# A change to a kernel

A Trainium2 kernel in raw Bass for eight cores. Each change is traced through the code before it is run; then its result is given, and at the end why.

## The inputs

From the reference program:

~~~python
D_MODEL = 1024
BATCH = 1
SEQ = 1024
DEPTH = 1
HEAD_DIM = 64
N_Q_HEADS = 8
N_KV_HEADS = 2
Q_PER_KV = N_Q_HEADS // N_KV_HEADS
ATTN_WIDTH = N_Q_HEADS * HEAD_DIM
KV_WIDTH = N_KV_HEADS * HEAD_DIM
WINDOW = 128
BLOCK = 128
ROPE_THETA = 500000.0
ROT_DIM = HEAD_DIM // 4
POOL_WINDOWS = (2, 4, 8, 16)
N_POOL_GROUPS = len(POOL_WINDOWS)
POOL_WIDTH = D_MODEL - ATTN_WIDTH
POOL_GROUP_WIDTH = POOL_WIDTH // N_POOL_GROUPS
MIX_WIDTH = ATTN_WIDTH + POOL_WIDTH
IN_PROJ_WIDTH = ATTN_WIDTH + 2 * KV_WIDTH + POOL_WIDTH
D_FF = 2816
FFN_RESIDUAL_WEIGHT = 0.5
LN_EPS = 1e-5
DEEPNORM_ALPHA = (2.0 * DEPTH) ** 0.25
DEEPNORM_BETA = (8.0 * DEPTH) ** -0.25
N_SUBLAYERS = 3
ADA_WIDTH = 3 * N_SUBLAYERS * D_MODEL
NEG_INF = -1e30
kernel_name = "hymba_swa_sink_multiscale_pool_macaron_deepnorm_adaln"
_drawn_inputs = setup_inputs
def setup_inputs(seed: int = 0) -> dict:
    key = jax.random.key(seed)
    ks = jax.random.split(key, 24)
    L, D = DEPTH, D_MODEL
    def nrm(k, shape, scale):
        return jax.random.normal(k, shape, jnp.float32) * scale
    v_cols = jnp.ones((IN_PROJ_WIDTH,), jnp.float32).at[
        ATTN_WIDTH + KV_WIDTH:ATTN_WIDTH + 2 * KV_WIDTH].set(DEEPNORM_BETA)
    return {
        "x": nrm(ks[0], (BATCH, SEQ, D), 1.0),
        "c": nrm(ks[1], (BATCH, D), 1.0),
        "w_ada": nrm(ks[2], (L, D, ADA_WIDTH), 0.1 * D ** -0.5),
        "b_ada": nrm(ks[3], (L, ADA_WIDTH), 0.01),
        "ffn1_w1": nrm(ks[4], (L, D, D_FF), D ** -0.5),
        "ffn1_w3": nrm(ks[5], (L, D, D_FF), D ** -0.5),
        "ffn1_w2": nrm(ks[6], (L, D_FF, D), DEEPNORM_BETA * D_FF ** -0.5),
        "ln1_g": 1.0 + nrm(ks[7], (L, D), 0.05),
        "ln1_b": nrm(ks[8], (L, D), 0.05),
        "w_in": nrm(ks[9], (L, D, IN_PROJ_WIDTH), D ** -0.5) * v_cols,
        "b_in": nrm(ks[10], (L, IN_PROJ_WIDTH), 0.01),
        "attn_sinks": nrm(ks[11], (L, N_Q_HEADS), 0.5),
        "w_pool": nrm(ks[12], (L, N_POOL_GROUPS, POOL_GROUP_WIDTH, POOL_GROUP_WIDTH), POOL_GROUP_WIDTH ** -0.5),
        "pool_scale": 1.0 + nrm(ks[13], (L, POOL_WIDTH), 0.1),
        "w_out": nrm(ks[14], (L, MIX_WIDTH, D), DEEPNORM_BETA * MIX_WIDTH ** -0.5),
        "b_out": nrm(ks[15], (L, D), 0.01),
        "ln2_g": 1.0 + nrm(ks[16], (L, D), 0.05),
        "ln2_b": nrm(ks[17], (L, D), 0.05),
        "ffn2_w1": nrm(ks[18], (L, D, D_FF), D ** -0.5),
        "ffn2_w3": nrm(ks[19], (L, D, D_FF), D ** -0.5),
        "ffn2_w2": nrm(ks[20], (L, D_FF, D), DEEPNORM_BETA * D_FF ** -0.5),
        "ln3_g": 1.0 + nrm(ks[21], (L, D), 0.05),
        "ln3_b": nrm(ks[22], (L, D), 0.05),
    }
def setup_inputs(seed=0):
    import zlib
    import numpy as np
    out = dict(_drawn_inputs(seed))
    spreads = {}
    factors = {'b_ada': 8.0, 'b_in': 21.408, 'attn_sinks': 30.059, 'b_out': 7.036}
    for name, (base, spread) in spreads.items():
        noise = np.random.default_rng([zlib.crc32(name.encode()), seed]).standard_normal(out[name].shape)
        drawn = base * np.exp(spread * noise) if base else spread * noise
        out[name] = __import__('jax').numpy.asarray(drawn.astype(out[name].dtype))
    for name, factor in factors.items():
        out[name] = (out[name] * factor).astype(out[name].dtype)
    return out
~~~

## The kernel

This version passes the check below. Parts that the changes do not touch are left out, as marked.

~~~python
import concourse.bass as bass
from concourse import mybir
from contextlib import ExitStack
NCORES = 8
P = 128
D = 1024
S = 1024
KC = D // P
H = 512
FF = 2816
BLOCKS = FF // (2 * P)
HEAD = 64
NH = 8
PER_KV = 4
IN_W = 1280
WIN = (2, 4, 8, 16)
ALPHA = 2.0 ** 0.25
EPS = 1e-5
PREV, OWN = 0, 1
ZA, ZB, ZC = BLOCKS, BLOCKS + 1, BLOCKS + 2
G0 = BLOCKS + 3
PANELS = G0 + BLOCKS
Z_COLS = {ZA: (0, 512), ZB: (512, 512), ZC: (1024, 256)}
Z_K, Z_V, Z_Q = 0, 128, 512
Z_POOL = (256, 384, 1024, 1152)
Z_PREV_W = 768
GATINGS = [(b, tile) for b in range(BLOCKS - 2) for tile in (PREV, OWN)]
GATINGS += [(b, tile) for tile in (PREV, OWN) for b in (BLOCKS - 2, BLOCKS - 1)]
E2 = len(GATINGS)
FIRST = 2
FRONT = 2 * FIRST
BUSY = range(FIRST, BLOCKS - 2)
GROUPS = H // P
EARLY = 4
SH1, SC1, GT1, SH2, SC2, GT2, SH3, SC3, GT3 = range(9)
LATE = (GT1, SH2, SC2, GT2, SH3, SC3, GT3)
GATES = (GT1, GT2, GT3)
PIECES = EARLY + 2 * len(LATE)
def unit_half(a):
    return LATE[(a - EARLY) // 2], (a - EARLY) % 2
def pieces_of(unit):
    return EARLY + 2 * (LATE.index(unit) + 1)
ADA_AHEAD = {2: (4,), 3: (5,), 4: (6, 7), 5: (8,), 6: (9,), 7: (10, 11), 8: (12,)}
SUMS_IN = {2: 4, 3: 6, 4: 6, 5: 6, 6: 6, 7: 4, 8: 4}
ADA_LAST, ADA_MIX, ADA_END = 13, (14, 15), (16, 17)
def sums_in(b):
    before, through = (sum(n for x, n in SUMS_IN.items() if x < b + y) for y in (0, 1))
    return [(EARLY + n // GROUPS, n % GROUPS) for n in range(before, through)], range(EARLY + before // GROUPS, EARLY + through // GROUPS)
SPREAD_AT = {11: (0, 0), 12: (0, 1)}
def stream():
    order = [("ada", 0), ("ada", 1), ("ada", 2), ("ada", 3), ("w", 0), ("w", 1), ("w2", 0), ("w", 2), ("w2", 1), ("w", 3)]
    for b in range(2, BLOCKS - 1):
        order += [("ada", a) for a in ADA_AHEAD.get(b, ())]
        order += [("w2", b)] + [("w", b + 2)] * (b + 2 < BLOCKS)
    order += [("ada", ADA_LAST), ("w2", BLOCKS - 1), ("w", ZA), ("w", ZB), ("w", ZC)] + [("ada", a) for a in ADA_MIX]
    order += [("wo", 0), ("wo", 1)] + [("w", w) for w in range(G0, G0 + 3)] + [("w2", BLOCKS), ("w2", BLOCKS + 1)]
    order += [("w", G0 + b) for b in range(3, 6)]
    for b in range(2, BLOCKS):
        order += [("w2", BLOCKS + b)] + ([("w", G0 + b + 4)] if b + 4 < BLOCKS else [])
        if b in ADA_END_AT:
            order.append(("ada", ADA_END[ADA_END_AT.index(b)]))
    return order
ADA_END_AT = (3, 6)
ADA_SUMS = ((4, 5), (7, 8))
RAW, HIGH = 6, 2
ORDER = stream()
STREAM = [what for what in ORDER if what[0] != "w2"]
PLACE = {what: n for n, what in enumerate(STREAM)}
QUARTERED = 6
V_BADA, V_G1, V_B1, V_G2, V_B2, V_BOUT, V_PS = 0, 72, 80, 88, 96, 104, 112
NV = 116
T_ID, T_OWN, T_OWN_T, T_PREV_T, T_ROPE, T_FLAG, T_NEG = 0, 128, 256, 384, 512, 576, 577
NT = 578
U1, U2P, U2O, U3 = 0, 8, 12, 16
def above(eng, sem, n):
    if n > 0:
        eng.wait_ge(sem, n)
def layer(nc, t, o_out):
    f32, f32r, u32 = mybir.dt.float32, mybir.dt.float32r, mybir.dt.uint32
    ALU, ACT, AX = mybir.AluOpType, mybir.ActivationFunctionType, mybir.AxisListType
    cur = [(nc.sbuf_base + 31) // 32 * 32]
    def at(name, shape, dtype, offset=None):
        size = 4
        for x in shape[1:]:
            size *= x
        if offset is None:
            offset = cur[0]
            cur[0] += (size + 31) // 32 * 32
        return nc.alloc_sbuf_tensor_at(name, shape, dtype, offset=offset)
    raw_at = cur[0]
    raw = [at(f"raw{s}", [P, KC, H], f32) for s in range(RAW)]
    piece = [at(f"piece{s}", [P, GROUPS, D], f32, raw_at + s * KC * H * 4) for s in range(RAW)]
    low = [at(f"low{s}", [P, KC, H], f32r, raw_at + s * KC * H * 4) for s in range(RAW)]
    high = [at(f"high{s}", [P, KC, H], f32r) for s in range(HIGH)]
    mixed = at("mixed", [P, KC, P], f32, cur[0])
    u_hi = at("u_hi", [P, 2, KC, P], f32r)
    u_lo = at("u_lo", [P, 2, KC, P], f32r)
    h = [at(f"h{i}", [P, D], f32) for i in range(2)]
    tmp = at("tmp", [P, D], f32)
    turned = tmp.rearrange("p (k n) -> p k n", n=P)
    gate = at("gate", [P, D], f32)
    c_row = at("c_row", [P, D], f32)
    c_one = tmp[0:1, :]
    g3_row, b3_row = (piece[(len(STREAM) - RAW) % RAW][:, i] for i in range(2))
    gated = at("gated", [P, 2, 2 * P], f32)
    gt_hi = [at(f"gt_hi{i}", [P, 2, P], f32r) for i in range(2)]
    gt_lo = [at(f"gt_lo{i}", [P, 2, P], f32r) for i in range(2)]
    tables = at("tables", [P, NT], f32)
    vec = at("vec", [P, NV], f32)
    ones = at("ones", [P, P], f32)
    mods = at("mods", [P, 9 * KC], f32)
    coef = at("coef", [P, 3, 2, KC], f32)
    keep = at("keep", [P, 2, 2, KC], f32)
    sinks = at("sinks", [P, 2 * NH], f32)
    stats = at("stats", [P, 18], f32)
    small = at("small", [P, 8 + 2 * 28 + KC], f32)
    warm = small[:, 5:6]
    mean_var, var_eps, half_pow, rstd = small[:, 0:2], small[:, 2:3], small[:, 3:4], small[:, 4:5]
    row_max, neg_max, sink_sh, sink_exp, row_sum, denom, recip = (
        [small[:, 8 + 28 * kv + 4 * i:12 + 28 * kv + 4 * i] for kv in range(2)] for i in range(7))
    neg_sinks = sinks[:, NH:]
    over = cur[0]
    w2_raw = [at(f"w2_raw{s}", [P, 2, D], f32) for s in range(2)]
    w2_lo = [at(f"w2_lo{s}", [P, 2, D], f32r, over + s * 2 * D * 4) for s in range(2)]
    w2_hi = [at(f"w2_hi{s}", [P, 2, D], f32r) for s in range(2)]
    end = cur[0]
    cur[0] = over
    z_own = at("z_own", [P, IN_W], f32)
    z_prev = at("z_prev", [P, Z_PREV_W], f32)
    q_t = at("q_t", [P, PER_KV, P], f32)
    k_t = at("k_t", [P, 2, P], f32)
    probs = at("probs", [P, 2, PER_KV, P], f32)
    pt = at("pt", [P, 2, PER_KV, P], f32)
    diff_t = at("diff_t", [P, 4, P], f32)
    b_in = at("b_in", [P, IN_W], f32)
    window = at("window", [P, 2, 4, P], f32)
    w_pool = at("w_pool", [P, 4, P], f32)
    cur[0] = max(cur[0], end)
    assert cur[0] <= nc.sbuf_usable_end, (cur[0], nc.sbuf_usable_end)
    ident = tables[:, T_ID:T_ID + P]
    z = (z_prev, z_own)
    ctx = ExitStack()
    with ctx:
        ps = ctx.enter_context(nc.psum_tensor("ps", [P, 8, H], f32))
        def sem(name):
            return ctx.enter_context(nc.semaphore(name))
        raw_in = [[sem(f"raw_in{s}_{q}") for q in range(GROUPS)] for s in range(RAW)]
        w2_in = [sem(f"w2_in{s}") for s in range(2)]
        vec_in, c_in, tables_in, x_in, sinks_in, mix_in = (sem(n) for n in ("vec_in", "c_in", "tables_in", "x_in", "sinks_in", "mix_in"))
        ones_ok, c_ok, warm_ok, c_spread = sem("ones_ok"), sem("c_ok"), sem("warm_ok"), sem("c_spread")
        high_ok, low_ok = sem("high_ok"), sem("low_ok")
        w2h_ok, w2l_ok = sem("w2h_ok"), sem("w2l_ok")
        ada_sum, mod_ok, coef_ok = sem("ada_sum"), sem("mod_ok"), sem("coef_ok")
        spread_done, gate_ok = sem("spread_done"), sem("gate_ok")
        x_t, u32_ok, uh_ok, u_ready = sem("x_t"), sem("u32_ok"), sem("uh_ok"), sem("u_ready")
        up_done, silu_ok, g_ok, t_done, gh_ok, gl_ok, down_done = (sem(n) for n in (
            "up_done", "silu_ok", "g_ok", "t_done", "gh_ok", "gl_ok", "down_done"))
        part_done, gated_sum, ln_in, ln_stat, ln_mv, ln_var, ln_rstd, n_ok, nt_done = (sem(n) for n in (
            "part_done", "gated_sum", "ln_in", "ln_stat", "ln_mv", "ln_var", "ln_rstd", "n_ok", "nt_done"))
        z_done, z_ok, rope_part, rope_ok, kt_done, kt_ok, qt_done, qt_ok = (sem(n) for n in (
            "z_done", "z_ok", "rope_part", "rope_ok", "kt_done", "kt_ok", "qt_done", "qt_ok"))
        diff_done, diff_ok, pool_done, pooled_ok = (sem(n) for n in ("diff_done", "diff_ok", "pool_done", "pooled_ok"))
        sink_ok, sc_done, prev_ok, sel_ok, max_ok, neg_ok, sd_ok, exp_ok, den_ok, rec_ok, prob_ok = (sem(n) for n in (
            "sink_ok", "sc_done", "prev_ok", "sel_ok", "max_ok", "neg_ok", "sd_ok", "exp_ok", "den_ok", "rec_ok", "prob_ok"))
        pt_done, pt_ok, pv_done, attn_ok, turned_ok = (sem(n) for n in ("pt_done", "pt_ok", "pv_done", "attn_ok", "turned_ok"))
        res_t, res_ok, keep_ok = sem("res_t"), sem("res_ok"), sem("keep_ok")
        last_in, centred, out_ok, stored = sem("last_in"), sem("centred"), sem("out_ok"), sem("stored")
        UP, TR = 4, 6
        def up_bank(e):
            return UP + (e if e < FRONT else e % 2)
        def tr_bank(e):
            return 2 + e if e < 2 else TR + e % 2
        def tick(w, q):
            return FIRST * q + w + 1 if w < FIRST else 4 * w + q + 1
        halves, parts = (slice(0, H), slice(H, D)), (slice(0, H), slice(H, H + 2 * P), slice(H + 2 * P, D))
        PARTS = [list(zip(cols, banks)) for cols, banks in ((halves, (0, 1)), (halves, (2, 3)), (parts, (4, 5, 1)), (halves, (2, 3)))]
        PARTS_BEFORE = [sum(len(p) for p in PARTS[:l]) for l in range(5)]
        def part_of(cols, bank):
            return ps[:, bank, 0:cols.stop - cols.start]
        NORM_BANKS = ((0, 1), (6, 7), (6, 7), (6, 7))
        RES_BANKS = {1: (6, 7), 2: (0, 1)}
        def step(e):
            if e < E2:
                return 0, GATINGS[e][0], GATINGS[e][1], GATINGS[e][0]
            return 1, e - E2, OWN, G0 + e - E2
        def panel_used(w):
            if w < BLOCKS:
                return up_done, GATINGS.index((w, OWN)) + 1
            if w < G0:
                return z_done, {ZA: 2, ZB: 3, ZC: 5}[w]
            return up_done, E2 + w - G0 + 1
        def down_through(e):
            if e < E2 and GATINGS[e][0] == BLOCKS - 1:
                return part_done, PARTS_BEFORE[GATINGS[e][1] + 1]
            return down_done, e + 1 - sum(b == BLOCKS - 1 for b, _ in GATINGS[:e])
        def w2_used(v):
            return down_through(GATINGS.index((v, OWN)) if v < BLOCKS else E2 + v - BLOCKS)
        def used(n):
            kind, x = STREAM[n]
            return {"w": panel_used(x), "wo": (part_done, PARTS_BEFORE[2] + 1 + 2 * x), "ada": (ada_sum, GROUPS * (x + 1))}[kind]
        def landed(eng, n, q):
            if n < QUARTERED:
                eng.wait_ge(raw_in[n % RAW][q], 16 * (n // RAW + 1))
            else:
                eng.wait_ge(raw_in[n % RAW][0], 16 * (n // RAW + 1))
        def width(w):
            return Z_COLS[w][1] if w in Z_COLS else H
        def low_part(eng, w, q0, q1):
            s = PLACE["w", w] % RAW
            for q in range(q0, q1):
                eng.wait_ge(high_ok, tick(w, q))
                k, n = slice(2 * q, 2 * q + 2), width(w)
                eng.tensor_tensor(low[s][:, k, 0:n], raw[s][:, k, 0:n], high[w % HIGH][:, k, 0:n].bitcast(f32),
                                  ALU.subtract).then_inc(low_ok, 1)
        block = ctx.enter_context(nc.Block())
        @block.sync
        def _(sp):
            def load(n, only=None):
                kind, x = STREAM[n]
                if n >= RAW:
                    sp.wait_ge(*used(n - RAW))
                dst = raw[n % RAW]
                if kind == "ada":
                    dst, src = piece[n % RAW], t["ada"][x]
                elif kind == "wo":
                    src = t["w_out"][x]
                elif x < BLOCKS:
                    src = t["up"][0, x]
                elif x < G0:
                    src = t["w_in"][:, :, Z_COLS[x][0]:Z_COLS[x][0] + Z_COLS[x][1]]
                    dst = dst[:, :, 0:width(x)]
                else:
                    src = t["up"][1, x - G0]
                if n < QUARTERED:
                    for q in range(GROUPS) if only is None else (only,):
                        rows = src.shape[1] // GROUPS
                        part = slice(q * rows, (q + 1) * rows)
                        sp.dma_start(dst[:, part], src[:, part]).then_inc(raw_in[n % RAW][q], 16)
                else:
                    sp.dma_start(dst[:, :, :], src).then_inc(raw_in[n % RAW][0], 16)
            def load_w2(v):
                if v == BLOCKS:
                    sp.wait_ge(pv_done, 2)
                elif v >= 2 and v != BLOCKS + 1:
                    sp.wait_ge(*w2_used(v - 2))
                sp.dma_start(w2_raw[v % 2][:, :, :], t["down"][v // BLOCKS, v % BLOCKS]).then_inc(w2_in[v % 2], 16)
            sp.dma_start(c_one, t["c"]).then_inc(c_in, 16)
            load(PLACE["ada", 0])
            sp.dma_start(vec[:, :], t["vec"]).then_inc(vec_in, 16)
            sp.dma_start(tables[:, :], t["tables"]).then_inc(tables_in, 16)
            for tile in range(2):
                sp.dma_start(h[tile][:, :], t["x_rows"][tile]).then_inc(x_in, 16)
            for q in range(EARLY):
                if q > 0:
                    load(PLACE["ada", q])
                for w in range(FIRST):
                    load(PLACE["w", w], q)
            for kind, x in ORDER[QUARTERED:]:
                if kind == "w2":
                    load_w2(x)
                else:
                    load(PLACE[kind, x])
            for half, cols in enumerate(halves):
                sp.wait_ge(out_ok, half + 1)
                sp.dma_start(o_out[:, cols], h[1][:, cols]).then_inc(stored, 16)
            sp.wait_ge(stored, 32)
        @block.gpsimd
        def _(pool):
            pool.memset(ones[:, :], 1.0).then_inc(ones_ok, 1)
            pool.memset(half_pow, -0.5).then_inc(ones_ok, 1)
            def rows(dst, name, landed):
                pool.dma_start(dst, t[name].broadcast_to([P, t[name].shape[1]])).then_inc(landed, 16)
            pool.wait_ge(ada_sum, EARLY * GROUPS)
            rows(sinks[:, 0:NH], "sinks", sinks_in)
            def power(l):
                pool.wait_ge(ln_var, l + 1)
                pool.tensor_tensor(rstd, var_eps, half_pow, ALU.pow).then_inc(ln_rstd, 1)
            power(0)
            pool.wait_ge(*w2_used(BLOCKS - 1))
            rows(b_in[:, :], "b_in", mix_in)
            pool.dma_start(window[:, :, :, :], t["window"]).then_inc(mix_in, 16)
            pool.dma_start(w_pool[:, :, :], t["w_pool"]).then_inc(mix_in, 16)
            power(1)
            power(2)
            pool.wait_ge(*used(len(STREAM) - RAW))
            rows(g3_row, "ln3_g", last_in)
            rows(b3_row, "ln3_b", last_in)
            power(3)
        @block.tensor
        def _(pe):
            def panel_product(out, w, tile, k0, k1, base=None, per=2, first=False, last=KC - 1):
                hs, ls, n = w % HIGH, PLACE["w", w] % RAW, width(w)
                for k in range(k0, k1):
                    if k % 2 == 0 and first:
                        pe.wait_ge(low_ok, tick(w, k // 2))
                    if base is not None and k % per == 0:
                        pe.wait_ge(u_ready, base + k // per + 1)
                    x_h, x_l = u_hi[:, tile, k], u_lo[:, tile, k]
                    pe.matmul(out, x_h, high[hs][:, k, 0:n], start=(k == 0), stop=False)
                    pe.matmul(out, x_h, low[ls][:, k, 0:n], start=False, stop=False)
                    mm = pe.matmul(out, x_l, high[hs][:, k, 0:n], start=False, stop=(k == last))
                return mm
            def bank(e):
                return ps[:, up_bank(e)]
            def up(e, k0=0, k1=KC, base=None):
                f, i, tile, w = step(e)
                if k0 == 0:
                    pe.wait_ge(g_ok, e - 3 if e < FRONT + 2 else e - 1)
                mm = panel_product(bank(e), w, tile, k0, k1, base, first=tile == PREV or f == 1)
                if k1 == KC:
                    mm.then_inc(up_done, 1)
                    return mm
            def gated_transposes(e):
                pe.wait_ge(g_ok, e + 1)
                if e >= 2:
                    pe.wait_ge(gl_ok, e - 1)
                if e in SPREAD_AT:
                    pe.wait_ge(gate_ok, 2 * SPREAD_AT[e][0] + SPREAD_AT[e][1] + 1)
                for j in range(2):
                    mm = pe.transpose(ps[:, tr_bank(e), j * P:(j + 1) * P], gated[:, e % 2, j * P:(j + 1) * P], ident)
                mm.then_inc(t_done, 1)
            def down(e):
                f, i, tile, w = step(e)
                v = BLOCKS * f + i
                s, last = v % 2, i == BLOCKS - 1
                pe.wait_ge(gl_ok, e + 1)
                pe.wait_ge(w2l_ok, 2 * v + 2)
                for cols, at_bank in PARTS[tile if f == 0 else 3]:
                    out = part_of(cols, at_bank)
                    for j in range(2):
                        pe.matmul(out, gt_hi[e % 2][:, j], w2_hi[s][:, j, cols], start=(i == 0 and j == 0), stop=False)
                        pe.matmul(out, gt_hi[e % 2][:, j], w2_lo[s][:, j, cols], start=False, stop=False)
                        mm = pe.matmul(out, gt_lo[e % 2][:, j], w2_hi[s][:, j, cols], start=False, stop=(last and j == 1))
                    if last:
                        mm.then_inc(part_done, 1)
                if not last:
                    mm.then_inc(down_done, 1)
            def spread(g, half, out):
                unit = GATES[g]
                pe.wait_ge(mod_ok, 2 * (pieces_of(unit) - 1 + half))
                for c in range(KC // 2):
                    k = unit * KC + KC // 2 * half + c
                    mm = pe.transpose(ps[:, out, c * P:(c + 1) * P], mods[:, k:k + 1].broadcast_to([P, P]), ident)
                mm.then_inc(spread_done, 1)
            def norm_transposes(l, tile):
                for k in range(KC):
                    if k % 4 == 0:
                        pe.wait_ge(n_ok, 2 * l + k // 4 + 1)
                    mm = pe.transpose(ps[:, NORM_BANKS[l][k // 4], k % 4 * P:(k % 4 + 1) * P], h[tile][:, k * P:(k + 1) * P], ident)
                    if k % 4 == 3:
                        mm.then_inc(nt_done, 1)
            def residual_transposes(l):
                for half in range(2):
                    pe.wait_ge(turned_ok, 8 * (l - 1) + 4 * half + 4)
                    for c in range(4):
                        mm = pe.transpose(ps[:, RES_BANKS[l][half], c * P:(c + 1) * P], turned[:, 4 * half + c], ident)
                    mm.then_inc(res_t, 1)
            pe.wait_ge(ones_ok, 2)
            pe.wait_ge(c_in, 16)
            for half in range(2):
                mm = pe.matmul(ps[:, TR + half], ones[0:1, :], c_one[:, half * H:(half + 1) * H], start=True, stop=True)
            mm.then_inc(c_spread, 1)
            pe.wait_ge(tables_in, 16)
            pe.wait_ge(x_in, 32)
            for k in range(KC):
                for tile in range(2):
                    n = k % 2 * 2 + tile
                    mm = pe.transpose(ps[:, k // 2, n * P:(n + 1) * P], h[tile][:, k * P:(k + 1) * P], ident)
                if k % 2 == 1:
                    mm.then_inc(x_t, 1)
            for q in range(EARLY):
                for e in range(FRONT):
                    f, i, tile, w = step(e)
                    mm = panel_product(bank(e), w, tile, 2 * q, 2 * q + 2, U1, per=1, first=tile == PREV)
                    if q == EARLY - 1:
                        mm.then_inc(up_done, 1)
            gated_transposes(0)
            gated_transposes(1)
            down(0)
            gated_transposes(2)
            down(1)
            gated_transposes(3)
            up(4)
            down(2)
            up(5, 0, 4)
            gated_transposes(4)
            up(5, 4, KC)
            down(3)
            down(4)
            for e in range(FRONT + 2, E2):
                up(e, 0, 4)
                gated_transposes(e - 1)
                if e in SPREAD_AT:
                    pe.wait_ge(gl_ok, e - 1)
                    spread(*SPREAD_AT[e], TR + e % 2)
                up(e, 4, KC)
                down(e - 1)
            gated_transposes(E2 - 1)
            norm_transposes(0, PREV)
            down(E2 - 1)
            pe.wait_ge(g_ok, E2)
            def project(w, tile, out, k0=0, k1=KC, base=None):
                mm = panel_product(ps[:, out, 0:width(w)], w, tile, k0, k1, base, first=tile == PREV or w == ZB)
                if k1 == KC:
                    mm.then_inc(z_done, 1)
            project(ZA, PREV, 4, 0, 6, U2P)
            pe.wait_ge(gl_ok, E2)
            norm_transposes(1, OWN)
            project(ZA, PREV, 4, 6, KC, U2P)
            project(ZA, OWN, 0, base=U2O)
            project(ZB, OWN, 1, 0, 4)
            pe.wait_ge(rope_ok, 2)
            for tile in range(2):
                mm = pe.transpose(ps[:, 2, tile * P:(tile + 1) * P], z[tile][:, Z_K:Z_K + P], ident)
            mm.then_inc(kt_done, 1)
            project(ZB, OWN, 1, 4, KC)
            project(ZC, PREV, 5)
            pe.wait_ge(rope_ok, 3)
            pe.wait_ge(kt_ok, 1)
            for c in range(PER_KV):
                mm = pe.transpose(ps[:, 3, c * P:(c + 1) * P], z_own[:, Z_Q + c * P:Z_Q + (c + 1) * P], ident)
            mm.then_inc(qt_done, 1)
            pe.wait_ge(z_ok, 1)
            project(ZC, OWN, 4)
            def out_product(part, ks, first, last):
                cols, out = part[0], part_of(*part)
                j = cols.start // H
                n = PLACE["wo", j]
                landed(pe, n, 0)
                for k in ks:
                    mm = pe.matmul(out, mixed[:, k], raw[n % RAW][:, k, cols.start - j * H:cols.stop - j * H],
                                   start=(first and k == ks[0]), stop=(last and k == ks[-1]))
                return mm
            def scores(kv):
                rows = slice(kv * HEAD, (kv + 1) * HEAD)
                above(pe, sel_ok, kv)
                for c in range(PER_KV):
                    mm = pe.matmul(ps[:, c // 2, c % 2 * 2 * P:(c % 2 + 1) * 2 * P], q_t[rows, c],
                                   k_t[rows].rearrange("p t n -> p (t n)"), start=True, stop=True)
                mm.then_inc(sc_done, 1)
            def prob_transposes(kv):
                pe.wait_ge(prob_ok, kv + 1)
                for c in range(PER_KV):
                    mm = pe.transpose(ps[:, TR + kv, c * P:(c + 1) * P], probs[:, kv, c], ident)
                mm.then_inc(pt_done, 1)
            def values(kv):
                rows = slice(kv * HEAD, (kv + 1) * HEAD)
                pe.wait_ge(pt_ok, 2 * kv + 2)
                for tile in (OWN, PREV):
                    v = z[tile][:, Z_V + kv * HEAD:Z_V + (kv + 1) * HEAD]
                    mm = pe.matmul(ps[rows, 2], v, pt[:, tile].rearrange("p c n -> p (c n)"), start=(tile == OWN), stop=(tile == PREV))
                mm.then_inc(pv_done, 1)
            def pool_group(tile, g):
                c0 = Z_POOL[g] - (IN_W - Z_PREV_W if tile == PREV and g >= 2 else 0)
                return z[tile][:, c0:c0 + P]
            pe.wait_ge(qt_ok, 1)
            scores(0)
            residual_transposes(1)
            pe.wait_ge(z_ok, 5)
            pe.wait_ge(mix_in, 48)
            for g in range(4):
                for tile in range(2):
                    mm = pe.matmul(ps[:, 2, g * P:(g + 1) * P], pool_group(tile, g), window[:, tile, g],
                                   start=(tile == 0), stop=(tile == 1))
            mm.then_inc(diff_done, 1)
            scores(1)
            pe.wait_ge(diff_ok, 1)
            for g in range(4):
                mm = pe.matmul(ps[:, 3, g * P:(g + 1) * P], w_pool[:, g], diff_t[:, g], start=True, stop=True)
            mm.then_inc(pool_done, 1)
            pe.wait_ge(res_ok, 2)
            prob_transposes(0)
            pe.wait_ge(pooled_ok, 4)
            out_product(PARTS[2][0], (4, 5, 6, 7), True, False)
            values(0)
            prob_transposes(1)
            spread(1, 0, 3)
            pe.wait_ge(sel_ok, 2)
            spread(1, 1, 0)
            values(1)
            for part in PARTS[2][1:]:
                out_product(part, (4, 5, 6, 7), True, False)
            pe.wait_ge(attn_ok, 2)
            for part in PARTS[2]:
                out_product(part, (0, 1, 2, 3), False, True).then_inc(part_done, 1)
            norm_transposes(2, OWN)
            for e in range(E2, E2 + BLOCKS):
                i = e - E2
                up(e, 0, 4, U3 if i == 0 else None)
                if i > 0:
                    gated_transposes(e - 1)
                up(e, 4, KC, U3 if i == 0 else None)
                if i == 0:
                    residual_transposes(2)
                else:
                    down(e - 1)
            gated_transposes(E2 + BLOCKS - 1)
            pe.wait_ge(res_ok, 4)
            for half in range(2):
                spread(2, half, half)
            down(E2 + BLOCKS - 1)
        @block.scalar
        def _(act):
            def high_part(w, q0, q1):
                n, width_w = PLACE["w", w], width(w)
                if w >= HIGH and q0 == 0:
                    act.wait_ge(*panel_used(w - HIGH))
                for q in range(q0, q1):
                    landed(act, n, q)
                    k = slice(2 * q, 2 * q + 2)
                    act.activation(high[w % HIGH][:, k, 0:width_w], raw[n % RAW][:, k, 0:width_w], ACT.Copy).then_inc(high_ok, 1)
            def w2_high(v, j):
                if j == 0:
                    act.wait_ge(w2_in[v % 2], 16 * (v // 2 + 1))
                    if v >= 2:
                        act.wait_ge(*w2_used(v - 2))
                act.activation(w2_hi[v % 2][:, j], w2_raw[v % 2][:, j], ACT.Copy).then_inc(w2h_ok, 1)
            def silu(e):
                act.wait_ge(up_done, e + 1)
                if e >= 2:
                    act.wait_ge(t_done, e - 1)
                act.activation(gated[:, e % 2], ps[:, up_bank(e), 0:2 * P], ACT.Silu).then_inc(silu_ok, 1)
            def gated_high(e):
                act.wait_ge(t_done, e + 1)
                if e >= 2:
                    act.wait_ge(*down_through(e - 2))
                src = ps[:, tr_bank(e), 0:2 * P].rearrange("p (j n) -> p j n", j=2)
                act.activation(gt_hi[e % 2][:, :, :], src, ACT.Copy).then_inc(gh_ok, 1)
            def modulate(l):
                sub = 1 + l // 2
                act.wait_ge(coef_ok, 3 * sub)
                for k in range(KC):
                    if k % 4 == 0:
                        act.wait_ge(nt_done, 2 * l + k // 4 + 1)
                    act.activation(tmp[:, k * P:(k + 1) * P], ps[:, NORM_BANKS[l][k // 4], k % 4 * P:(k % 4 + 1) * P], ACT.Identity,
                                   bias=coef[:, sub, 1, k:k + 1], scale=coef[:, sub, 0, k:k + 1]).then_inc(u32_ok, 1)
            def residual(l):
                act.wait_ge(keep_ok, 5)
                act.wait_ge(u_ready, (U2O, U3)[l - 1] + KC // 2)
                for k in range(KC):
                    act.activation(turned[:, k], ps[:, NORM_BANKS[l][k // 4], k % 4 * P:(k % 4 + 1) * P], ACT.Identity,
                                   bias=keep[:, l - 1, 1, k:k + 1], scale=keep[:, l - 1, 0, k:k + 1]).then_inc(turned_ok, 1)
            def residual_store(l):
                for half in range(2):
                    act.wait_ge(res_t, 2 * (l - 1) + half + 1)
                    act.activation(h[0][:, half * H:(half + 1) * H], ps[:, RES_BANKS[l][half]], ACT.Copy).then_inc(res_ok, 1)
            def gate_store(g, half, bank):
                act.wait_ge(spread_done, 2 * g + half + 1)
                if g > 0:
                    act.wait_ge(gated_sum, PARTS_BEFORE[g + 1])
                act.activation(gate[:, half * H:(half + 1) * H], ps[:, bank], ACT.Copy,
                               scale=1.0 if GATES[g] == GT2 else 0.5).then_inc(gate_ok, 1)
            def spread_gate(e):
                if e in SPREAD_AT:
                    gate_store(*SPREAD_AT[e], TR + e % 2)
            def load_table(func):
                act.wait_ge(ones_ok, 2)
                act.activation(warm, ones[:, 0:1], func).then_inc(warm_ok, 1)
            load_table(ACT.Silu)
            act.wait_ge(c_spread, 1)
            act.activation(c_row[:, :], ps[:, TR:TR + 2].rearrange("p b n -> p (b n)"), ACT.Silu).then_inc(c_ok, 1)
            for q in range(EARLY):
                act.wait_ge(mod_ok, 2 * (q + 1))
                act.wait_ge(x_t, q + 1)
                above(act, u_ready, 2 * q - 2)
                high_part(0, q, q + 1)
                for k in (2 * q, 2 * q + 1):
                    src, m = ps[:, q, k % 2 * 2 * P:(k % 2 + 1) * 2 * P], coef[:, 0]
                    act.activation(tmp[:, k % 4 * 2 * P:(k % 4 + 1) * 2 * P], src, ACT.Identity,
                                   bias=m[:, 1, k:k + 1], scale=m[:, 0, k:k + 1]).then_inc(u32_ok, 1)
                    act.activation(u_hi[:, :, k], src.rearrange("p (t n) -> p t n", t=2), ACT.Identity,
                                   bias=m[:, 1, k:k + 1], scale=m[:, 0, k:k + 1]).then_inc(uh_ok, 1)
                high_part(1, q, q + 1)
            silu(0)
            silu(1)
            gated_high(0)
            for j in range(2):
# ... lines 578 to 588 left out
            for i in BUSY:
# ... lines 590 to 598 left out
                spread_gate(2 * i + 2)
            e = E2 - 4
            silu(e)
            high_part(BLOCKS - 1, 0, 4)
# ... lines 603 to 623 left out
            def pooled():
                act.wait_ge(pool_done, 1)
                for g in range(4):
                    act.activation(mixed[:, 4 + g], ps[:, 3, g * P:(g + 1) * P], ACT.Copy, scale=vec[:, V_PS + g:V_PS + g + 1]).then_inc(pooled_ok, 1)
            def prev_scores(kv):
                act.wait_ge(sc_done, kv + 1)
                src = ps[:, 0:2].rearrange("p b (c k) -> p (b c) k", c=2)[:, :, 0:P]
                act.activation(probs[:, kv], src, ACT.Identity, bias=tables[:, T_NEG:T_NEG + 1],
                               scale=tables[:, T_FLAG:T_FLAG + 1]).then_inc(prev_ok, 1)
            def exps(kv):
                act.wait_ge(neg_ok, kv + 1)
                for c in range(PER_KV):
                    act.activation(probs[:, kv, c], probs[:, kv, c], ACT.Exp, bias=neg_max[kv][:, c:c + 1], scale=HEAD ** -0.5,
                                   accum_out=row_sum[kv][:, c:c + 1]).then_inc(exp_ok, 1)
                act.wait_ge(sd_ok, kv + 1)
                act.activation(sink_exp[kv], sink_sh[kv], ACT.Exp).then_inc(exp_ok, 1)
            def attended(kv):
                rows = slice(kv * HEAD, (kv + 1) * HEAD)
                act.wait_ge(pv_done, kv + 1)
                act.activation(mixed[rows, 0:PER_KV], ps[rows, 2].rearrange("p (c n) -> p c n", c=PER_KV), ACT.Copy).then_inc(attn_ok, 1)
# ... lines 644 to 660 left out
            residual(2)
            for e in range(E2, E2 + BLOCKS):
                i = e - E2
                silu(e)
                for j in range(2):
# ... lines 666 to 676 left out
        def _(dve):
            def w2_low(v, j0, j1):
                for j in range(j0, j1):
                    dve.wait_ge(w2h_ok, 2 * v + j + 1)
                    dve.tensor_tensor(w2_lo[v % 2][:, j], w2_raw[v % 2][:, j], w2_hi[v % 2][:, j].bitcast(f32), ALU.subtract).then_inc(w2l_ok, 1)
            def gate_product(e):
                dve.wait_ge(silu_ok, e + 1)
                dve.tensor_tensor(gated[:, e % 2], gated[:, e % 2], ps[:, up_bank(e), 2 * P:4 * P], ALU.mult).then_inc(g_ok, 1)
            def gated_low(e):
                dve.wait_ge(gh_ok, e + 1)
                src = ps[:, tr_bank(e), 0:2 * P].rearrange("p (j n) -> p j n", j=2)
                dve.tensor_tensor(gt_lo[e % 2][:, :, :], src, gt_hi[e % 2][:, :, :].bitcast(f32), ALU.subtract).then_inc(gl_ok, 1)
            def ada(a, g0=0, g1=GROUPS):
                n = PLACE["ada", a]
                for g in range(g0, g1):
                    if a < EARLY:
                        out = coef[:, 0, g // 2, 2 * a + g % 2:2 * a + g % 2 + 1]
                    else:
                        k = unit_half(a)[0] * KC + GROUPS * unit_half(a)[1] + g
                        out = mods[:, k:k + 1]
                    landed(dve, n, g)
                    row = piece[n % RAW][:, g]
                    dve.scalar_tensor_tensor(row, row, 1.0, c_row[:, :], ALU.mult, ALU.mult, accum_out=out).then_inc(ada_sum, 1)
# ... lines 700 to 712 left out
            def coefs(s):
                a, b = coef[:, s, 0], coef[:, s, 1]
                sh, sc = (mods[:, u * KC:(u + 1) * KC] for u in ((SH2, SC2), (SH3, SC3))[s - 1])
                g, beta = (vec[:, v:v + KC] for v in ((V_G1, V_B1), (V_G2, V_B2))[s - 1])
                dve.wait_ge(mod_ok, 2 * pieces_of((SC2, SC3)[s - 1]))
                dve.scalar_tensor_tensor(a, sc, 1.0, g, ALU.add, ALU.mult).then_inc(coef_ok, 1)
                dve.scalar_tensor_tensor(b, sc, 1.0, beta, ALU.add, ALU.mult).then_inc(coef_ok, 1)
                dve.wait_ge(coef_ok, 3 * s - 1)
                dve.tensor_tensor(b, b, sh, ALU.add).then_inc(coef_ok, 1)
            def keep_coefs(l):
                g, beta = (vec[:, v:v + KC] for v in ((V_G1, V_B1), (V_G2, V_B2))[l - 1])
                dve.tensor_scalar(keep[:, l - 1, 0], g, ALPHA, None, ALU.mult).then_inc(keep_ok, 1)
                if l == 2:
                    dve.tensor_scalar(keep[:, 1, 1], beta, ALPHA, None, ALU.mult).then_inc(keep_ok, 1)
                    return
                bias = small[:, 64:64 + KC]
                dve.wait_ge(mod_ok, 2 * pieces_of(GT2))
                dve.tensor_tensor(bias, mods[:, GT2 * KC:(GT2 + 1) * KC], vec[:, V_BOUT:V_BOUT + KC], ALU.mult).then_inc(keep_ok, 1)
                dve.wait_ge(keep_ok, 4)
                dve.scalar_tensor_tensor(keep[:, 0, 1], beta, ALPHA, bias, ALU.mult, ALU.add).then_inc(keep_ok, 1)
            def first_input(k):
                u = tmp[:, k % 4 * 2 * P:(k % 4 + 1) * 2 * P].rearrange("p (t n) -> p t n", t=2)
                dve.wait_ge(u32_ok, k + 1)
                dve.wait_ge(uh_ok, k + 1)
                dve.tensor_tensor(u_lo[:, :, k], u, u_hi[:, :, k].bitcast(f32), ALU.subtract).then_inc(u_ready, 1)
            def input_parts(l, tile):
                for pair in range(KC // 2):
                    u = tmp[:, 2 * pair * P:(2 * pair + 2) * P].rearrange("p (k n) -> p k n", k=2)
                    x_h, x_l = u_hi[:, tile, 2 * pair:2 * pair + 2], u_lo[:, tile, 2 * pair:2 * pair + 2]
                    dve.wait_ge(u32_ok, KC * (l + 1) + 2 * pair + 2)
                    dve.tensor_copy(x_h, u).then_inc(uh_ok, 1)
                    dve.wait_ge(uh_ok, KC + KC // 2 * l + pair + 1)
                    dve.tensor_tensor(x_l, u, x_h.bitcast(f32), ALU.subtract).then_inc(u_ready, 1)
# ... lines 746 to 765 left out
            def normalise(l):
                x = h[0] if l == 0 else h[1]
                dve.wait_ge(ln_rstd, l + 1)
                for cols in halves:
                    dve.tensor_scalar(x[:, cols], x[:, cols], mean_var[:, 0:1], rstd, ALU.subtract, ALU.mult).then_inc(n_ok, 1)
            dve.wait_ge(c_ok, 1)
            ada(0)
            dve.wait_ge(vec_in, 16)
            for q in range(EARLY):
# ... lines 775 to 778 left out
                if q + 1 < EARLY:
                    ada(q + 1, 0, 1)
                low_part(dve, 1, q, q + 1)
                if q + 1 < EARLY:
                    ada(q + 1, 1, 4)
            gate_product(0)
            gate_product(1)
# ... lines 786 to 795 left out
            for i in BUSY:
# ... lines 797 to 800 left out
                for a, g in sums[:n // 4]:
                    ada(a, g, g + 1)
                gated_low(2 * i)
                for a in sums_in(i - 1)[1]:
                    ada_store(a)
                for a, g in sums[n // 4:n - n // 3]:
                    ada(a, g, g + 1)
                gate_product(2 * i + 1)
                low_part(dve, i + 1, 2, 4)
                for a, g in sums[n - n // 3:]:
                    ada(a, g, g + 1)
                gated_low(2 * i + 1)
                w2_low(i + 1, 0, 2)
            e = E2 - 4
            gate_product(e)
            low_part(dve, BLOCKS - 1, 0, 4)
            gated_low(e)
            for a in sums_in(BLOCKS - 3)[1]:
                ada_store(a)
            ada(ADA_LAST, 0, 2)
            coefs(1)
            keep_coefs(2)
# ... lines 823 to 827 left out
            gated_low(e + 1)
            ada(ADA_LAST, 2, 4)
            gate_product(e + 2)
            norm_stats(0)
# ... lines 832 to 837 left out
            low_part(dve, ZA, 3, 4)
            input_parts(0, PREV)
            norm_stats(1)
            ada_store(ADA_LAST)
# ... lines 842 to 844 left out
            def z_store(n):
                w, tile = ((ZA, PREV), (ZA, OWN), (ZB, OWN), (ZC, PREV), (ZC, OWN))[n]
                c0, cn = Z_COLS[w]
                dve.wait_ge(z_done, n + 1)
                if n == 0:
                    dve.wait_ge(mix_in, 48)
                to = Z_PREV_W - cn if (w, tile) == (ZC, PREV) else c0
                dve.tensor_tensor(z[tile][:, to:to + cn], ps[:, z_bank[n], 0:cn], b_in[:, c0:c0 + cn], ALU.add).then_inc(z_ok, 1)
            def rotate(r, tile, c0, heads, stored_z):
# ... lines 854 to 866 left out
            def softmax(kv):
                own = ps[:, 0:2].rearrange("p b (c k) -> p (b c) k", c=2)[:, :, P:2 * P]
                mask = tables[:, T_OWN:T_OWN + P].bitcast(u32).unsqueeze(1).broadcast_to([P, PER_KV, P])
                dve.wait_ge(prev_ok, kv + 1)
                dve.copy_predicated(out=probs[:, kv], mask=mask, data=own).then_inc(sel_ok, 1)
                dve.wait_ge(sel_ok, kv + 1)
                dve.tensor_reduce(row_max[kv], probs[:, kv], AX.X, ALU.max).then_inc(max_ok, 1)
                dve.wait_ge(max_ok, kv + 1)
                dve.scalar_tensor_tensor(neg_max[kv], row_max[kv], -HEAD ** -0.5, neg_sinks[:, PER_KV * kv:PER_KV * (kv + 1)],
                                         ALU.mult, ALU.min).then_inc(neg_ok, 1)
                dve.wait_ge(neg_ok, kv + 1)
                dve.tensor_tensor(sink_sh[kv], neg_max[kv], sinks[:, PER_KV * kv:PER_KV * (kv + 1)], ALU.add).then_inc(sd_ok, 1)
            def probabilities(kv):
                dve.wait_ge(exp_ok, 5 * (kv + 1))
                dve.tensor_tensor(denom[kv], row_sum[kv], sink_exp[kv], ALU.add).then_inc(den_ok, 1)
                dve.wait_ge(den_ok, kv + 1)
                dve.reciprocal(recip[kv], denom[kv]).then_inc(rec_ok, 1)
                dve.wait_ge(rec_ok, kv + 1)
                dve.tensor_tensor(probs[:, kv], probs[:, kv], recip[kv].unsqueeze(2).broadcast_to([P, PER_KV, P]), ALU.mult).then_inc(prob_ok, 1)
            def masked(kv):
                dve.wait_ge(pt_done, kv + 1)
                above(dve, pv_done, kv)
                for tile, m in ((OWN, T_OWN_T), (PREV, T_PREV_T)):
                    dve.tensor_tensor(pt[:, tile], ps[:, TR + kv].rearrange("p (c n) -> p c n", c=PER_KV),
                                      tables[:, m:m + P].unsqueeze(1).broadcast_to([P, PER_KV, P]), ALU.mult).then_inc(pt_ok, 1)
            input_parts(1, OWN)
            z_store(0)
            rotate(0, PREV, Z_K, 2, 1)
            low_part(dve, ZB, 1, 2)
            z_store(1)
            rotate(1, OWN, Z_K, 2, 2)
            low_part(dve, ZB, 2, 4)
            low_part(dve, ZC, 0, 4)
            ada(ADA_MIX[0], 0, 1)
            z_store(2)
            rotate(2, OWN, Z_Q, NH, 3)
            z_store(3)
            ada(ADA_MIX[0], 1, 4)
            z_store(4)
            dve.wait_ge(sink_ok, 1)
            softmax(0)
            ada(ADA_MIX[1], 0, 2)
            probabilities(0)
            softmax(1)
            masked(0)
            probabilities(1)
            ada(ADA_MIX[1], 2, 4)
            masked(1)
            for a in ADA_MIX:
# ... lines 916 to 922 left out
            low_part(dve, G0 + 1, 1, 4)
            for e in range(E2, E2 + BLOCKS):
                i = e - E2
                gate_product(e)
                w2_low(BLOCKS + i, 0, 2)
                if i + 2 < BLOCKS:
                    low_part(dve, G0 + i + 2, 0, 2)
                for n, a in enumerate(ADA_END):
                    if i == ADA_SUMS[n][1]:
                        ada(a, 2, 4)
                        ada_store(a)
                gated_low(e)
                if i + 2 < BLOCKS:
                    low_part(dve, G0 + i + 2, 2, 4)
                for n, a in enumerate(ADA_END):
                    if i == ADA_SUMS[n][0]:
                        ada(a, 0, 2)
            norm_stats(3)
            dve.wait_ge(last_in, 32)
# ... lines 942 to 948 left out
def _tables(core):
# ... lines 950 to 960 left out
    window = np.zeros((P, 2, 4, P), np.float32)
    for tile in (PREV, OWN):
        pos = (core - 1 + tile) * P + np.arange(P)
        ang = (pos.astype(np.float32)[:, None] * freq[None]).astype(np.float64)
# ... lines 965 to 970 left out
def _chunks(a):
    return a.reshape(a.shape[0] // P, P, a.shape[1]).swapaxes(0, 1)
def kernel(**inputs):
# ... lines 974 to 983 left out
    def columns(*names):
        return [_chunks(v[n].reshape(-1, 1))[:, :, 0] for n in names]
    ada = v["w_ada"].T.reshape(9, KC, P, D)
    early = [np.concatenate([ada[u, 2 * q:2 * q + 2] for u in (SC1, SH1)]) for q in range(EARLY)]
    late = [ada[unit, GROUPS * half:GROUPS * (half + 1)] for unit, half in map(unit_half, range(EARLY, PIECES))]
    up, down = [], []
    for f in ("ffn1", "ffn2"):
        w1, w3 = (v[f + n].reshape(D, BLOCKS, 2 * P) for n in ("_w1", "_w3"))
        up.append(np.concatenate([w1, w3], axis=2).reshape(KC, P, BLOCKS, H).transpose(2, 1, 0, 3))
        down.append(v[f + "_w2"].reshape(BLOCKS, 2, P, D).swapaxes(1, 2))
    w_out = v["w_out"][mix_rows]
    shared = {
        "vec": np.concatenate([*columns("b_ada", "ln1_g", "ln1_b", "ln2_g", "ln2_b", "b_out", "pool_scale")], axis=1),
        "ada": np.stack(early + late).swapaxes(1, 2),
        "up": np.stack(up), "down": np.stack(down),
        "w_in": _chunks(v["w_in"][:, z_cols]),
        "w_out": np.stack([_chunks(w_out[:, j * H:(j + 1) * H]) for j in range(2)]),
# ... lines 1001 to 1012 left out
    t = {name: nc.dram_tensor(name, a.shape, mybir.dt.from_np(a.dtype), kind="ExternalInput").ap() for name, a in in_maps[0].items()}
    out = nc.dram_tensor("out", (P, D), mybir.dt.float32, kind="ExternalOutput").ap()
# ... lines 1015 to 1018 left out
~~~

## The check

Each version is built for the chip and then run in the instruction-level simulator with its race detector on. The run must end, and the outputs must be finite and agree with the reference within bounds. A version can fail by a data race, a semaphore race, a deadlock, NaN or inf, wrong values, a read of memory that it has not written, or a refusal by the build. The simulator fills memory that was never written with NaN and refuses most reads of bytes that still belong to an earlier tile. The race detector takes semaphore waits and drains, with what follows from them, as order. Queue order serves between TensorE's matmuls and transposes, except in the row-tile case below; on another engine it does not order a compute instruction's write after an earlier compute instruction's read, whatever the distance. It also counts as data races, when nothing orders them, two engines on one PSUM bank and 32-partition quadrant, reads included; two matmuls from different row tiles of one tiling mode into one bank and quadrant; and two Pool instructions in which different Q7 cores both read or both write the same 16 partitions, the cores being counted from each operand's start partition. A wait on an engine's compute instruction covers its earlier compute instructions. Most reads of SBUF or PSUM bytes last written under another tensor's name are refused, padding included.

## Change 1, to the kernel above

~~~diff
--- before.py
+++ after.py
@@ -50,8 +50,8 @@
 def stream():
     order = [("ada", 0), ("ada", 1), ("ada", 2), ("ada", 3), ("w", 0), ("w", 1), ("w2", 0), ("w", 2), ("w2", 1), ("w", 3)]
     for b in range(2, BLOCKS - 1):
-        order += [("ada", a) for a in ADA_AHEAD.get(b, ())]
-        order += [("w2", b)] + [("w", b + 2)] * (b + 2 < BLOCKS)
+        ahead = [("ada", a) for a in ADA_AHEAD.get(b, ())]
+        order += ahead[:1] + [("w2", b)] + ahead[1:] + [("w", b + 2)] * (b + 2 < BLOCKS)
     order += [("ada", ADA_LAST), ("w2", BLOCKS - 1), ("w", ZA), ("w", ZB), ("w", ZC)] + [("ada", a) for a in ADA_MIX]
     order += [("wo", 0), ("wo", 1)] + [("w", w) for w in range(G0, G0 + 3)] + [("w2", BLOCKS), ("w2", BLOCKS + 1)]
     order += [("w", G0 + b) for b in range(3, 6)]
@@ -386,7 +386,6 @@
             gated_transposes(4)
             up(5, 4, KC)
             down(3)
-            down(4)
             for e in range(FRONT + 2, E2):
                 up(e, 0, 4)
                 gated_transposes(e - 1)
@@ -394,7 +393,11 @@
                     pe.wait_ge(gl_ok, e - 1)
                     spread(*SPREAD_AT[e], TR + e % 2)
                 up(e, 4, KC)
-                down(e - 1)
+                if step(e)[2] == PREV and e <= E2 - 4:
+                    down(e - 2)
+                    down(e - 1)
+                elif e >= E2 - 3:
+                    down(e - 1)
             gated_transposes(E2 - 1)
             norm_transposes(0, PREV)
             down(E2 - 1)
~~~

### Trace

1. Hunks.
 - `stream()`: for each b in 2..9, `("w2", b)` moves ahead of the second ada piece. It touches the SP queue order, `w2_raw`, `piece`, `w2_in` and `raw_in`.
 - PE front: `down(4)` is removed before the loop. It touches `gt_hi[0]`, `w2_hi[0]`, banks 0-1 and `down_done`.
 - PE loop: `down(e - 1)` is replaced by a pair at PREV steps up to `E2 - 4`, and by a single from `E2 - 3` on.

2. Constants. BLOCKS = 11. `GATINGS` has e = 2b + tile for e = 0..17, then 18 = (9,PREV), 19 = (10,PREV), 20 = (9,OWN), 21 = (10,OWN), so E2 = 22.

3. Stream order. `ADA_AHEAD` has two pieces only at b = 4 and b = 7. At b = 4 the order becomes ada6, w2 4, ada7, w6; at b = 7 it becomes ada10, w2 7, ada11, w9. At b = 9 `ahead` is empty, `ahead[:1]` is empty, and w2 9 stays. `STREAM` filters w2 out, so `PLACE`, slots and `raw_in` counts keep their values (ada6 = 12, ada7 = 13, w6 = 14, ada10 = 19, ada11 = 20, w9 = 21).

4. Can SP now block ada7 behind w2 4 in a cycle? `load_w2(4)` waits `w2_used(2)`, which is down(5), `down_done` 6. ada7 waits `used(7)`, panel w3, `up_done` 8, which is up(7). PE issues down(5) at e = 6, before up(7). ada7 could not load earlier anyway. For b = 7, w2 7 waits down(11), issued at e = 12, while ada11 waits `used(14)`, w6, `up_done` 14, which is up(13). Closed the same way.

5. Coverage of downs. e = 6 is PREV: down(4), down(5). e = 7 is OWN and below 19: none. e = 8: down(6), down(7). e = 12: down(10), down(11). e = 18: tile PREV and 18 <= 18, so down(16), down(17). e = 19: tile PREV but 19 > 18, so the elif gives down(18). e = 20: down(19). e = 21: down(20). After the loop comes down(21). Each of 4..21 occurs once and in the old order, so `down_through` counts still name the same products, and start flags at i = 0 (e = 0, 1) are untouched.

6. Which downs are later? Odd ones stay: down(5) at e = 6 as before, down(17) at e = 18 as before. Even ones 4, 6, .., 16 move one step later (down(4) from before up(6) to after it).

7. Who waits for an even down? `gated_high(e)` waits `t_done` e+1 and `down_through(e - 2)`. `gated_high(6)` needs down(4), now at e = 6, but also `gated_transposes(6)`, at e = 7. `gated_high(8)` needs down(6) at e = 8, while its transposes come at e = 9. `gated_high(18)` needs down(16) at e = 18, transposes at e = 19. The later condition already comes after the down on PE. `w2_high` and `load_w2` wait only through `w2_used`, which names odd downs here.

8. Does the pair need anything that cannot come? At e = 8, down(6) needs `gl_ok` 7 and down(7) needs `gl_ok` 8. `gated_low(7)` needs `gated_high(7)`: `t_done` 8 (issued at e = 8 before the pair) and down(5) (e = 6). `gated_transposes(7)` needs `g_ok` 8 and `gl_ok` 6, available without down(6). `w2l_ok` 8 was also required by the unmoved down(7). Parts of the ACT BUSY order are left out. The new ordering adds only down(2i-2) ahead of down(2i-1), with smaller or equal counts than the latter requires.

9. Are gated operands overwritten before a delayed down reads them? down(6) reads slot 0 of `gt_hi` and `gt_lo`; the next writer is `gated_high(8)`, guarded by `down_done` 7, then `gated_low(8)` behind `gh_ok`. `w2_hi[1]` and `w2_lo[1]` for v = 3 are rewritten for v = 5, guarded by down(7), which comes after down(6) on PE. The skill's TensorE page states that matmuls complete in program order.

10. PSUM. In the loop, downs use banks 0-1 (PREV) and 2-3 (OWN); up uses 4-5; transposes and spread use 6-7. During the loop no printed ACT or DVE line reads 0-3. At e = 11 spread writes bank 7 after `gl_ok` 10, and at e = 12 bank 6 after `gl_ok` 11; neither wait involves a down. `gate_store` with g = 0 skips `gated_sum`. Bank 0 and 1 readers wait for `part_done`, whose first increments are in down(19), still before down(20).

11. Does `w2_in` mix transfers? w2 4 is issued after down(5), whose operands required w2 2's arrival to have been consumed. Counts 16, 32, 48 on slot 0 remain separated.

12. Weighing: no fault was met. The riskiest new access is the delayed down(2i) read of `gt_hi[0]`, closed by `act.wait_ge(*down_through(e - 2))`. The forecast is that the version ends and gives the same sums in the same order.

Verdict before the run: it passes the check (chance of passing: 96 in 100).

### Result

The version passed the check.

## Why change 1 passed

A near version deadlocked:

~~~text
DeadlockException: Deadlock detected!
simulate(): machine quiescent with 8 timeline(s) still parked — deadlock:
  Core 0: DVE waits for ACT, ACT waits for PE, PE waits for DVE.
  Core 0: DVE is stuck at I-3141 (TensorTensor, kernel.py:691): gh_ok (Sem153) is 18 and must be >= 19. ACT I-2409 (Activation, kernel.py:531) would add 1, but ACT is stuck at it; 14 more instructions would add to it.
  Core 0: ACT is stuck at I-2409 (Activation, kernel.py:531): down_done (Sem155) is 16 and must be >= 17. PE I-1205 (Matmult, kernel.py:333) would add 1, but comes 12 instructions after I-1193, where PE is stuck; 11 more instructions would add to it.
[cut]
~~~

From that version to this one:

~~~diff
--- before.py
+++ after.py
@@ -394,5 +394,5 @@
                     spread(*SPREAD_AT[e], TR + e % 2)
                 up(e, 4, KC)
-                if step(e)[2] == PREV and e < E2 - 4:
+                if step(e)[2] == PREV and e <= E2 - 4:
                     down(e - 2)
                     down(e - 1)
~~~

The riskiest place was the boundary e = 18, the last PREV gating whose previous two products are still owed. Here `e <= E2 - 4` (22 - 4 = 18) admits it, so `down(16)` and `down(17)` are issued there; e = 19 then takes the `elif`.

The near version's `e < E2 - 4` excludes 18, and `elif e >= E2 - 3` begins at 19. No branch runs at e = 18, so those two products are never issued. `down_done` stops at 16, from `down(0)` to `down(15)`. ACT in `gated_high(18)` waits `down_through(16)`, which is 17. DVE in `gated_low(18)` waits `gh_ok` 19 and sees 18. PE at e = 19 goes on to `down(18)`, which waits `gl_ok` 19. The three wait in a ring. The message's PE increment, 12 instructions past the stuck one, fits the 12 matmuls of a PREV `down`; the 11 further increments fit `down(20)` plus ten in the second FFN.

For the other moved products, `gated_high(2i)` waits for `down(2i-2)`, which PE issues before `gated_transposes(2i)`, so the delay closes no cycle. The deciding rule comes from the code: every counted `down` must be issued, before PE waits for what follows from it.

On a chip. No chip run of this version is shown, and a pass in the simulator leaves that open.

The trace in hindsight. The forecast held. Step 5 decided it: "18 <= 18, so down(16), down(17)" is exactly the trip the near version loses, and step 7 shows that the delayed even products still precede the transposes ACT needs. Recounted: the `PLACE` values, `up_done` 8 and 14, `down_done` 6 and 7, `gl_ok` 7 and 8, spread banks 7 and 6. One remark in step 10 is false as an account of the dependencies: "neither wait involves a down". `gl_ok` 10 stands behind `gated_high(9)`, which waits for `down(7)`, and `gl_ok` 11 stands behind `gated_high(10)`, which waits for the delayed `down(8)`. PE issues these at e = 8 and e = 10, before the spreads at e = 11 and e = 12, so no cycle closes and the verdict is not touched. Step 8 leaned on ACT's and DVE's partly left-out BUSY order, and step 10 on `norm_stats`, which is left out, for the readers of banks 0 and 1; the pass settles both doubts for the simulator only.

To carry over. When per-step products are grouped into pairs under a loop condition, list the trips at the boundary between the paired and single branches, confirm each index is issued exactly once, and check that each delayed one precedes the PE work its waiter also needs.
